# Layer 2 prologue: weight-unit high halves 2 to 5 move from ScalarE to VectorE, and the first two projection groups are evicted inside the normalisation loop

A Trainium2 kernel in raw Bass, reviewed for correctness before it was run.

## The reference

~~~python
import math
import jax, jax.numpy as jnp
from jax import lax
import numpy as np
D_MODEL = 1024
BATCH = 1
SEQ = 1024
DEPTH = 2
CHUNK = 64
EPS = 1e-6
NEG = -1e30
N_EVEN = (DEPTH + 1) // 2
N_ODD = DEPTH // 2
SSD_HEADS = 16
SSD_HEAD_DIM = 64
SSD_INNER = SSD_HEADS * SSD_HEAD_DIM
SSD_GROUPS = 2
SSD_HPG = SSD_HEADS // SSD_GROUPS
SSD_STATE = 128
SSD_GN = SSD_GROUPS * SSD_STATE
SSD_XBC = SSD_INNER + 2 * SSD_GN
SSD_CONV = 4
ML_HEADS = 4
ML_QK_DIM = 128
ML_V_DIM = 256
ML_QK = ML_HEADS * ML_QK_DIM
ML_INNER = ML_HEADS * ML_V_DIM
ML_CONV = 4
DA_HEADS = 8
DA_QK_DIM = 64
DA_V_DIM = 2 * DA_QK_DIM
DA_QK = DA_HEADS * 2 * DA_QK_DIM
DA_INNER = DA_HEADS * DA_V_DIM
Q_BLOCK = 128
ALIBI_SLOPES = tuple(2.0 ** (-8.0 * (h + 1) / DA_HEADS) for h in range(DA_HEADS))
AB_SIZES = (SSD_INNER, SSD_XBC, SSD_HEADS, ML_INNER, ML_QK, ML_QK, ML_INNER, ML_HEADS, ML_HEADS, ML_INNER)
AB_SPLITS = tuple(int(s) for s in np.cumsum(AB_SIZES)[:-1])
AB_COLS = int(sum(AB_SIZES))
AB_OUT = SSD_INNER + ML_INNER
C_SIZES = (DA_QK, DA_QK, DA_INNER, DA_INNER)
C_SPLITS = tuple(int(s) for s in np.cumsum(C_SIZES)[:-1])
C_COLS = int(sum(C_SIZES))
kernel_name = 'hybrid_ssd_mlstm_diffattn_chunk_causal'
def _f32(a):
    return a.astype(jnp.float32)
def _rms(x):
    return x * lax.rsqrt(jnp.mean(x * x, axis=-1, keepdims=True) + EPS)
def _rmsnorm(x, g):
    xf = _f32(x)
    return (_rms(xf) * _f32(g)).astype(x.dtype)
def _causal_conv(x, w, b):
    k = w.shape[0]
    c = x.shape[-1]
    y = lax.conv_general_dilated(x, w[:, None, :], window_strides=(1,), padding=[(k - 1, 0)],
                                 dimension_numbers=('NWC', 'WIO', 'NWC'), feature_group_count=c)
    return y + b
def _ssd(xbc, dt_raw, z, conv_w, conv_b, dt_bias, a_log, d_skip, norm_g):
    bsz, seqlen, _ = xbc.shape
    nc = seqlen // CHUNK
    xbc = jax.nn.silu(_causal_conv(xbc, conv_w, conv_b))
    xs, bm, cm = jnp.split(xbc, [SSD_INNER, SSD_INNER + SSD_GN], axis=-1)
    xs = xs.reshape(bsz, nc, CHUNK, SSD_GROUPS, SSD_HPG, SSD_HEAD_DIM)
    bm = bm.reshape(bsz, nc, CHUNK, SSD_GROUPS, SSD_STATE)
    cm = cm.reshape(bsz, nc, CHUNK, SSD_GROUPS, SSD_STATE)
    dt = jax.nn.softplus(dt_raw + dt_bias).reshape(bsz, nc, CHUNK, SSD_GROUPS, SSD_HPG)
    a = -jnp.exp(a_log).reshape(SSD_GROUPS, SSD_HPG)
    a_cs = jnp.cumsum(dt * a, axis=2)
    xdt = xs * dt[..., None]
    causal = jnp.tril(jnp.ones((CHUNK, CHUNK), dtype=bool))[None, None, :, :, None, None]
    seg = a_cs[:, :, :, None] - a_cs[:, :, None, :]
    decay = jnp.where(causal, jnp.exp(jnp.where(causal, seg, 0.0)), 0.0)
    cb = jnp.einsum('bclgn,bcsgn->bclsg', cm, bm)
    y_diag = jnp.einsum('bclsg,bclsgr,bcsgrp->bclgrp', cb, decay, xdt)
    def step(state, inp):
        xdt_c, b_c, c_c, acs_c = inp
        y_off = jnp.einsum('blgn,bgrpn->blgrp', c_c, state) * jnp.exp(acs_c)[..., None]
        to_end = jnp.exp(acs_c[:, -1:] - acs_c)
        new_state = state * jnp.exp(acs_c[:, -1])[..., None, None] + \
            jnp.einsum('blgn,blgr,blgrp->bgrpn', b_c, to_end, xdt_c)
        return new_state, y_off
    state0 = jnp.zeros((bsz, SSD_GROUPS, SSD_HPG, SSD_HEAD_DIM, SSD_STATE), jnp.float32)
    mv = lambda t: jnp.moveaxis(t, 1, 0)
    _, y_off = lax.scan(step, state0, (mv(xdt), mv(bm), mv(cm), mv(a_cs)))
    y = y_diag + jnp.moveaxis(y_off, 0, 1) + xs * d_skip.reshape(SSD_GROUPS, SSD_HPG)[:, :, None]
    y = y.reshape(bsz, seqlen, SSD_INNER) * jax.nn.silu(z)
    yg = _rms(y.reshape(bsz, seqlen, SSD_GROUPS, SSD_INNER // SSD_GROUPS))
    return yg.reshape(bsz, seqlen, SSD_INNER) * norm_g
def _mlstm(q, k, v, i_raw, f_raw, o_raw, z, conv_w, conv_b, i_bias, f_bias, norm_g):
    bsz, seqlen, _ = v.shape
    nc = seqlen // CHUNK
    qk = jax.nn.silu(_causal_conv(jnp.concatenate([q, k], axis=-1), conv_w, conv_b))
    q, k = jnp.split(qk, 2, axis=-1)
    q = q.reshape(bsz, nc, CHUNK, ML_HEADS, ML_QK_DIM)
    k = k.reshape(bsz, nc, CHUNK, ML_HEADS, ML_QK_DIM) * (ML_QK_DIM ** -0.5)
    v = v.reshape(bsz, nc, CHUNK, ML_HEADS, ML_V_DIM)
    ig = (i_raw + i_bias).reshape(bsz, nc, CHUNK, ML_HEADS)
    bcum = jnp.cumsum(jax.nn.log_sigmoid(f_raw + f_bias).reshape(bsz, nc, CHUNK, ML_HEADS), axis=2)
    causal = jnp.tril(jnp.ones((CHUNK, CHUNK), dtype=bool))[None, :, :, None]
    def step(carry, inp):
        c_mem, n_mem, m_prev = carry
        q_c, k_c, v_c, ig_c, b_c = inp
        d_log = jnp.where(causal, b_c[:, :, None] - b_c[:, None, :] + ig_c[:, None, :], NEG)
        inter_log = b_c + m_prev[:, None]
        m_t = jnp.maximum(inter_log, jnp.max(d_log, axis=2))
        w_intra = jnp.exp(d_log - m_t[:, :, None])
        w_inter = jnp.exp(inter_log - m_t)
        s = jnp.einsum('bthd,bshd->btsh', q_c, k_c) * w_intra
        num = jnp.einsum('btsh,bshv->bthv', s, v_c) + \
            w_inter[..., None] * jnp.einsum('bthd,bhdv->bthv', q_c, c_mem)
        den = jnp.sum(s, axis=2) + w_inter * jnp.einsum('bthd,bhd->bth', q_c, n_mem)
        h = num / jnp.maximum(jnp.abs(den), jnp.exp(-m_t))[..., None]
        b_end = b_c[:, -1]
        g_log = b_end[:, None] - b_c + ig_c
        m_new = jnp.maximum(b_end + m_prev, jnp.max(g_log, axis=1))
        g = jnp.exp(g_log - m_new[:, None])
        dec = jnp.exp(b_end + m_prev - m_new)
        c_new = dec[..., None, None] * c_mem + jnp.einsum('bsh,bshd,bshv->bhdv', g, k_c, v_c)
        n_new = dec[..., None] * n_mem + jnp.einsum('bsh,bshd->bhd', g, k_c)
        return (c_new, n_new, m_new), h
    carry0 = (jnp.zeros((bsz, ML_HEADS, ML_QK_DIM, ML_V_DIM), jnp.float32),
              jnp.zeros((bsz, ML_HEADS, ML_QK_DIM), jnp.float32),
              jnp.zeros((bsz, ML_HEADS), jnp.float32))
    mv = lambda t: jnp.moveaxis(t, 1, 0)
    _, h = lax.scan(step, carry0, (mv(q), mv(k), mv(v), mv(ig), mv(bcum)))
    h = jnp.moveaxis(h, 0, 1).reshape(bsz, seqlen, ML_HEADS, ML_V_DIM)
    h = h * jax.nn.sigmoid(o_raw).reshape(bsz, seqlen, ML_HEADS, ML_V_DIM)
    h = _rms(h).reshape(bsz, seqlen, ML_INNER) * norm_g
    return h * jax.nn.silu(z)
def _diff_attn(q, k, v, z, lam_q1, lam_k1, lam_q2, lam_k2, subln_g, lambda_init):
    bsz, seqlen, _ = q.shape
    q = q.reshape(bsz, seqlen, DA_HEADS, 2, DA_QK_DIM)
    k = k.reshape(bsz, seqlen, DA_HEADS, 2, DA_QK_DIM)
    v = v.reshape(bsz, seqlen, DA_HEADS, DA_V_DIM)
    lam = jnp.exp(jnp.sum(lam_q1 * lam_k1)) - jnp.exp(jnp.sum(lam_q2 * lam_k2)) + lambda_init
    slopes = jnp.asarray(ALIBI_SLOPES, jnp.float32)
    key_pos = jnp.arange(seqlen)
    key_chunk = key_pos // CHUNK
    nb = seqlen // Q_BLOCK
    qb = jnp.moveaxis(q.reshape(bsz, nb, Q_BLOCK, DA_HEADS, 2, DA_QK_DIM), 1, 0)
    scale = DA_QK_DIM ** -0.5
    def block(args):
        q_blk, blk = args
        q_pos = blk * Q_BLOCK + jnp.arange(Q_BLOCK)
        s = jnp.einsum('bqhjd,bkhjd->bhjqk', q_blk, k) * scale
        dist = jnp.abs(q_pos[:, None] - key_pos[None, :]).astype(jnp.float32)
        allowed = key_chunk[None, :] <= (q_pos // CHUNK)[:, None]
        s = s - (slopes[:, None, None] * dist)[None, :, None]
        p = jax.nn.softmax(jnp.where(allowed, s, -jnp.inf), axis=-1)
        a = p[:, :, 0] - lam * p[:, :, 1]
        return jnp.einsum('bhqk,bkhv->bqhv', a, v)
    o = lax.map(block, (qb, jnp.arange(nb)))
    o = jnp.moveaxis(o, 0, 1).reshape(bsz, seqlen, DA_HEADS, DA_V_DIM)
    o = _rms(o) * subln_g * (1.0 - lambda_init)
    return o.reshape(bsz, seqlen, DA_INNER) * jax.nn.silu(z)
def setup_inputs(seed: int = 0) -> dict:
    key = jax.random.key(seed)
    ks = jax.random.split(key, 24)
    nrm = lambda k, shape, sc: jax.random.normal(k, shape, jnp.float32) * sc
    u = jax.random.uniform(ks[5], (N_EVEN, SSD_HEADS), jnp.float32)
    dt0 = jnp.exp(u * (math.log(0.1) - math.log(0.001)) + math.log(0.001))
    return {
        'x': nrm(ks[0], (BATCH, SEQ, D_MODEL), 1.0),
        'ab_norm_g': 1.0 + nrm(ks[1], (N_EVEN, D_MODEL), 0.02),
        'ab_w_in': nrm(ks[2], (N_EVEN, D_MODEL, AB_COLS), D_MODEL ** -0.5),
        'ab_ssd_conv_w': nrm(ks[3], (N_EVEN, SSD_CONV, SSD_XBC), SSD_CONV ** -0.5),
        'ab_ssd_conv_b': nrm(ks[4], (N_EVEN, SSD_XBC), 0.01),
        'ab_dt_bias': dt0 + jnp.log(-jnp.expm1(-dt0)),
        'ab_a_log': jnp.log(jax.random.uniform(ks[6], (N_EVEN, SSD_HEADS), jnp.float32, 1.0, 16.0)),
        'ab_d_skip': 1.0 + nrm(ks[7], (N_EVEN, SSD_HEADS), 0.1),
        'ab_ssd_norm_g': 1.0 + nrm(ks[8], (N_EVEN, SSD_INNER), 0.02),
        'ab_ml_conv_w': nrm(ks[9], (N_EVEN, ML_CONV, 2 * ML_QK), ML_CONV ** -0.5),
        'ab_ml_conv_b': nrm(ks[10], (N_EVEN, 2 * ML_QK), 0.01),
        'ab_i_bias': nrm(ks[11], (N_EVEN, ML_HEADS), 0.1),
        'ab_f_bias': jnp.linspace(3.0, 6.0, ML_HEADS, dtype=jnp.float32)[None] + nrm(ks[12], (N_EVEN, ML_HEADS), 0.1),
        'ab_ml_norm_g': 1.0 + nrm(ks[13], (N_EVEN, ML_INNER), 0.02),
        'ab_w_out': nrm(ks[14], (N_EVEN, AB_OUT, D_MODEL), AB_OUT ** -0.5),
        'c_norm_g': 1.0 + nrm(ks[15], (N_ODD, D_MODEL), 0.02),
        'c_w_in': nrm(ks[16], (N_ODD, D_MODEL, C_COLS), D_MODEL ** -0.5),
        'c_lam_q1': nrm(ks[17], (N_ODD, DA_QK_DIM), 0.1),
        'c_lam_k1': nrm(ks[18], (N_ODD, DA_QK_DIM), 0.1),
        'c_lam_q2': nrm(ks[19], (N_ODD, DA_QK_DIM), 0.1),
        'c_lam_k2': nrm(ks[20], (N_ODD, DA_QK_DIM), 0.1),
        'c_subln_g': 1.0 + nrm(ks[21], (N_ODD, DA_V_DIM), 0.02),
        'c_w_out': nrm(ks[22], (N_ODD, DA_INNER, D_MODEL), DA_INNER ** -0.5),
        'final_norm_g': 1.0 + nrm(ks[23], (D_MODEL,), 0.02),
    }
def reference(x, ab_norm_g, ab_w_in, ab_ssd_conv_w, ab_ssd_conv_b, ab_dt_bias, ab_a_log, ab_d_skip,
              ab_ssd_norm_g, ab_ml_conv_w, ab_ml_conv_b, ab_i_bias, ab_f_bias, ab_ml_norm_g, ab_w_out,
              c_norm_g, c_w_in, c_lam_q1, c_lam_k1, c_lam_q2, c_lam_k2, c_subln_g, c_w_out,
              final_norm_g):
    for layer in range(DEPTH):
        if layer % 2 == 0:
            i = layer // 2
            h = _f32(_rmsnorm(x, ab_norm_g[i]))
            proj = h @ _f32(ab_w_in[i])
            z_a, xbc, dt_raw, z_b, q, k, v, ig, fg, og = jnp.split(proj, AB_SPLITS, axis=-1)
            y_a = _ssd(xbc, dt_raw, z_a, _f32(ab_ssd_conv_w[i]), _f32(ab_ssd_conv_b[i]), _f32(ab_dt_bias[i]),
                       _f32(ab_a_log[i]), _f32(ab_d_skip[i]), _f32(ab_ssd_norm_g[i]))
            y_b = _mlstm(q, k, v, ig, fg, og, z_b, _f32(ab_ml_conv_w[i]), _f32(ab_ml_conv_b[i]),
                         _f32(ab_i_bias[i]), _f32(ab_f_bias[i]), _f32(ab_ml_norm_g[i]))
            y = jnp.concatenate([y_a, y_b], axis=-1) @ _f32(ab_w_out[i])
        else:
            i = layer // 2
            h = _f32(_rmsnorm(x, c_norm_g[i]))
            proj = h @ _f32(c_w_in[i])
            q, k, v, z = jnp.split(proj, C_SPLITS, axis=-1)
            lambda_init = 0.8 - 0.6 * math.exp(-0.3 * layer)
            y_c = _diff_attn(q, k, v, z, _f32(c_lam_q1[i]), _f32(c_lam_k1[i]), _f32(c_lam_q2[i]),
                             _f32(c_lam_k2[i]), _f32(c_subln_g[i]), lambda_init)
            y = y_c @ _f32(c_w_out[i])
        x = x + y.astype(x.dtype)
    return _rmsnorm(x, final_norm_g)
_drawn_inputs = setup_inputs
def setup_inputs(seed=0):
    import zlib
    import numpy as np
    out = dict(_drawn_inputs(seed))
    spreads = {}
    factors = {'ab_ssd_conv_b': 6.856,
     'ab_ssd_norm_g': 5.0,
     'ab_ml_conv_b': 8.0,
     'ab_i_bias': 8.0,
     'ab_ml_norm_g': 7.642,
     'c_norm_g': 5.3,
     'c_lam_q1': 3.461,
     'c_lam_k1': 7.145,
     'c_lam_q2': 7.974,
     'c_lam_k2': 8.0,
     'c_subln_g': 8.0,
     'final_norm_g': 2.911}
    for name, (base, spread) in spreads.items():
        noise = np.random.default_rng([zlib.crc32(name.encode()), seed]).standard_normal(out[name].shape)
        drawn = base * np.exp(spread * noise) if base else spread * noise
        out[name] = __import__('jax').numpy.asarray(drawn.astype(out[name].dtype))
    for name, factor in factors.items():
        out[name] = (out[name] * factor).astype(out[name].dtype)
    return out
~~~

## The kernel before

This version passed the check below.

Parts that the change does not touch are left out, as marked.

~~~python
from contextlib import ExitStack
import numpy as np
import concourse.bass as bass
from concourse import mybir
F32 = mybir.dt.float32
F32R = mybir.dt.float32r
BF16 = mybir.dt.bfloat16
ALU = mybir.AluOpType
ACT = mybir.ActivationFunctionType
AX = mybir.AxisListType
P = 128
SEQ = 1024
D = 1024
TILES = SEQ // P
KT = D // P
BLK = 512
EPS = 1e-6
MASKED = -1e30
SSD_HEADS, SSD_DIM, SSD_STATE, SSD_GROUPS = 16, 64, 128, 2
SSD_INNER = SSD_HEADS * SSD_DIM
SSD_XBC = SSD_INNER + 2 * SSD_GROUPS * SSD_STATE
ML_HEADS, ML_QK, ML_V = 4, 128, 256
ML_INNER = ML_HEADS * ML_V
CONV = 4
GATES = SSD_HEADS + 2 * ML_HEADS
DECAYS = SSD_HEADS + ML_HEADS
XBC_T = SSD_XBC // P
QK_T = 2 * ML_HEADS * ML_QK // P
FEAT_T = XBC_T + QK_T
AB_OUT_T = (SSD_INNER + ML_INNER) // P
DA_HEADS, DA_QK, DA_V = 8, 64, 128
C_ZA = 0
C_XBC = C_ZA + SSD_INNER
C_DT = C_XBC + SSD_XBC
C_ZB = C_DT + SSD_HEADS
C_Q = C_ZB + ML_INNER
C_K = C_Q + ML_HEADS * ML_QK
C_V = C_K + ML_HEADS * ML_QK
C_IG = C_V + ML_INNER
C_OG = C_IG + 2 * ML_HEADS
# ... lines 41 to 52 left out
class Part:
    def __init__(self, nc, ctx, tag):
        self.nc, self.ctx, self.tag = nc, ctx, tag
    def sb(self, name, shape, dt=F32):
        return self.ctx.enter_context(self.nc.sbuf_tensor(f"{self.tag}_{name}", shape, dt))
    def ps(self, name, shape, dt=F32):
        return self.ctx.enter_context(self.nc.psum_tensor(f"{self.tag}_{name}", shape, dt))
    def sem(self, name):
        return self.nc.alloc_semaphore(f"{self.tag}_{name}")
# ... lines 62 to 72 left out
def projection(nc, tag, x, w_in, rows, feat_cols, feat_out, tok_blocks, tok_out, conv=False, gate_out=None):
# ... lines 74 to 77 left out
    with ExitStack() as ctx:
# ... lines 79 to 85 left out
        XIN = 4
# ... lines 87 to 95 left out
        EARLY = TILES // 2
        BEHIND = ((4, 5), (6,), (7,), ())
# ... lines 98 to 109 left out
        FIRST_ORDER = [0, 2, 4, 6, 1, 3, 5, 7]
        FIRST = 4
# ... lines 112 to 204 left out
        def _(gp):
# ... lines 206 to 211 left out
            for t in range(TILES):
                r = rstd[t % 2][:, :]
                gp.wait_ge(squared, t + 1)
                if t >= 2:
                    gp.wait_ge(*((diag_ok, t - 1) if t - 2 < EARLY else (normed, t - 1 - EARLY)))
                gp.tensor_scalar(r, sumsq[t % 2][:, :], 1.0 / D, EPS, ALU.mult, ALU.add).then_inc(mean_ok, 1)
                gp.wait_ge(mean_ok, t + 1)
# ... lines 219 to 230 left out
        def _(act):
# ... lines 232 to 261 left out
            if conv:
                def feature_block(b, order=range(8)):
                    for f in range(4):
                        for s in (0, 1):
                            o = 2 * f + s
                            act.wait_ge(full, b * 8 + (order.index(o) + 1))
                            nc.scalar.copy(c_raw[f % 2][:, CONV - 1 + s * BLK:CONV - 1 + (s + 1) * BLK],
                                           bank[o][:, :]).then_inc(conv_in, 1)
# ... lines 270 to 274 left out
            for b in range(0 if not conv else nf, nb):
                func = ACT.Copy if b < nf else tok_blocks[b - nf][1]
                for o in range(8):
                    k = b - (nf if conv else 0)
                    act.wait_ge(full, 8 * b + (FIRST_ORDER.index(o) if b == 0 else o) + 1)
                    act.wait_ge(stored[o % 4], 16 * (2 * k + o // 4))
                    nc.scalar.activation(stage[o % 4][:, :], bank[o][:, :], func).then_inc(staged, 1)
# ... lines 282 to 286 left out
        def _(dve):
# ... lines 288 to 322 left out
            def split_block(n, par, prior):
                dve.wait_ge(w_landed[par], prior * 16 + 16 * par)
                if not isinstance(n, int) or n >= 2:
                    dve.wait_ge(full, (n - 1) * 8)
                dve.tensor_copy(w_hi[par][:, :, :], w_raw[par][:, :, :]).then_inc(hi_ok, 1)
                dve.wait_ge(hi_ok, n + FIRST)
# ... lines 329 to 359 left out
        def _(pe):
            def transpose_tile(t):
                pe.wait_ge(*((diag_ok, t + 1) if t < EARLY else (normed, t - EARLY + 1)))
                if t == 1:
                    pe.wait_ge(cols_ok, 1)
# ... lines 365 to 379 left out
            def feature_output(par, o):
                f, s = o // 2, o % 2
                fs, ts = slice(f * P, (f + 1) * P), slice(s * BLK, (s + 1) * BLK)
                products(bank[o][:, :], [pair for k in range(KT) for pair in (
                    (w_hi[par][:, k, fs], h_hi[:, k, ts]), (w_hi[par][:, k, fs], h_lo[:, k, ts]),
                    (w_lo[par][:, k, fs], h_hi[:, k, ts]))]).then_inc(full, 1)
            def feature_block(n, par, prior):
                pe.wait_ge(split, n + FIRST)
# ... lines 388 to 390 left out
            def token_block(n, par, prior):
                pe.wait_ge(split, n + FIRST)
                for o in range(8):
# ... lines 394 to 400 left out
                    products(bank[o][:, :], [pair for k in range(KT) for pair in (
                        (h_hi[:, k, ts], w_hi[par][:, k, :]), (h_hi[:, k, ts], w_lo[par][:, k, :]),
                        (h_lo[:, k, ts], w_hi[par][:, k, :]))]).then_inc(full, 1)
            transpose_tile(0)
            pe.wait_ge(rows_in, 16 * len(rows))
# ... lines 406 to 430 left out
T_DT, T_DA, T_EACS, T_NACS, T_U, T_EMT = 0, 16, 32, 48, 64, 68
T_ALL = 72
# ... lines 433 to 439 left out
OUT_QT = 4
# ... lines 441 to 444 left out
def scan_gates(nc, keep, gate_rows, dt_bias, a_log, i_bias, f_bias, feat, tok, chunk, load_consts):
    with ExitStack() as ctx:
# ... lines 447 to 468 left out
        ones = m.sb("ones", [P, P])
        table, maxrows, ident, tri = keep["table"], keep["maxrows"], keep["ident"], keep["tri"]
        p_raw = m.ps("p_raw", [P, 512])
        p_vec = m.ps("p_vec", [P, 512])
# ... lines 473 to 489 left out
        MAXIMA_DONE = 27 + 2 * TILES
# ... lines 491 to 503 left out
        def _(gp):
            n = 0
            gp.memset(ident[:, :], 0.0).then_inc(pool_ok, 1)
            gp.memset(keep["ident_bf"][:, :], 0.0).then_inc(pool_ok, 1)
            gp.memset(ones[:, :], 1.0).then_inc(pool_ok, 1)
            gp.memset(tri[:, :], 1.0).then_inc(pool_ok, 1)
            gp.memset(keep["later"][:, :], 0.0).then_inc(pool_ok, 1)
            gp.memset(keep["head_row"][:, :, :], 1.0).then_inc(pool_ok, 1)
            gp.memset(ones_row[:, :], 1.0).then_inc(pool_ok, 1)
            gp.memset(m_prev[:, :], 0.0).then_inc(pool_ok, 1)
            gp.memset(keep["half"][:, :], -0.5).then_inc(pool_ok, 1)
            gp.wait_ge(pool_ok, 9)
            for t in (ident, keep["ident_bf"]):
                gp.affine_select(out=t[:, :], in_=t[:, :], compare_op=ALU.not_equal, fill=1.0, base=0,
                                 pattern=[[-1, P]], channel_multiplier=1).then_inc(pool_ok, 1)
            gp.affine_select(out=tri[:, :], in_=tri[:, :], compare_op=ALU.is_ge, fill=0.0, base=0,
                             pattern=[[1, P]], channel_multiplier=-1).then_inc(pool_ok, 1)
            gp.affine_select(out=keep["later"][:, :], in_=keep["later"][:, :], compare_op=ALU.is_ge, fill=MASKED,
                             base=0, pattern=[[1, P]], channel_multiplier=-1).then_inc(pool_ok, 1)
            gp.affine_select(out=keep["head_row"][:, :, :], in_=keep["head_row"][:, :, :], compare_op=ALU.is_equal,
                             fill=0.0, base=0, pattern=[[1, ML_HEADS], [0, P]],
                             channel_multiplier=-1).then_inc(pool_ok, 1)
# ... lines 526 to 625 left out
def scan_chunks(nc, keep, yT, feat, tok, chunk, w_out, w_ahead):
    VW = ML_V + 1
    HG = SSD_HEADS // SSD_GROUPS
    XS, BT, CT, QT, KTL = 0, 8, 10, 12, 16
    with ExitStack() as ctx:
# ... lines 631 to 658 left out
        gcols = m.sb("gcols", [P, AB_OUT_T])
        ident, ident_bf, tri, later = keep["ident"], keep["ident_bf"], keep["tri"], keep["later"]
        head_row, half, table, maxrows = keep["head_row"], keep["half"], keep["table"], keep["maxrows"]
        ps = m.ps("ps", [P, 8, 512])
        names = """drow_T cols_T cols_ok drow_ok v_ones zero_ok g_ok mr_ok
# ... lines 664 to 668 left out
        S = {n: m.sem(n) for n in names}
# ... lines 670 to 672 left out
        TURNS = ((2, 3), (0, 1))
# ... lines 674 to 1004 left out
def out_projection(nc, tag, yT, x, w_out, w_ahead, x1):
    HALF = D // 2
    QT, Q = OUT_QT, AB_OUT_T // OUT_QT
    PIECES = 2 * Q
    with ExitStack() as ctx:
# ... lines 1010 to 1018 left out
        S = {n: m.sem(n) for n in "a_yhi a_whi d_ylo d_wlo p_part d_x1 x_landed x1_stored".split()}
# ... lines 1020 to 1074 left out
        def _(pe):
            for i in range(PIECES):
# ... lines 1077 to 1079 left out
                for t in range(TILES):
                    if t % 4 == 0:
                        pe.wait_ge(S["d_ylo"], 2 * i + t // 4 + 1)
                    if j and q == 0:
                        pe.wait_ge(S["d_x1"], t + 1)
                    for k in range(QT):
                        h, l = y_hi[i % 2][:, t, k, :], y_lo[i % 2][:, t, k, :]
                        pe.matmul(ps[:, t, :], h, wh[:, k, :], start=(q == 0 and k == 0), stop=False)
                        pe.matmul(ps[:, t, :], h, wl[:, k, :], start=False, stop=False)
                        mm = pe.matmul(ps[:, t, :], l, wh[:, k, :], start=False, stop=(q == Q - 1 and k == QT - 1))
                    mm.then_inc(S["p_part"], 1)
UNITS_RING = 6
W_RAW = 2
def layer2(nc, x1, norm_g, w_in, lams, subln_g, w_out, final_g, yt_dram, z_dram, out):
    LAMBDA_INIT = 0.8 - 0.6 * float(np.exp(-0.3))
    SCALE = DA_QK ** -0.5
    H = DA_HEADS
    SLOPES = [2.0 ** (-8.0 * (h + 1) / H) for h in range(H)]
    N = TILES * H
    F = DA_QK
# ... lines 1100 to 1103 left out
    U_PROJ = len(units)
# ... lines 1105 to 1115 left out
    G = len(groups)
    group_of = {g: i for i, g in enumerate(groups)}
    qk_upto = [sum(kind in "qk" for kind, _, _ in groups[:i + 1]) for i in range(G)]
    def units_in(g):
        kind, a, _ = groups[g]
        return [unit_of[("v", 4 * a + f)] for f in range(4)] if kind == "v" else [unit_of[(kind, a)]]
    last_use = {u: max(g for g in range(G) if u in units_in(g)) for u in range(U_PROJ)}
    PRE = 2
    quota = {-1: 20} | {n: q for h, q in enumerate((12, 6, 6, 8, 12, 6, 4, 6)) for n in range(8 * h, 8 * h + 8)}
    quota |= {n: 9 if n < N - 3 else 0 for n in range(N - TILES, N)}
    plan, at = {}, PRE * KT
    for n in range(-1, N):
        a = quota[n] * 3 // 4
        plan[n] = ((at, min(at + a, G * KT)), (min(at + a, G * KT), min(at + quota[n], G * KT)))
        at = min(at + quota[n], G * KT)
    assert at == G * KT
    ended = {n: [[g for g in range(G) if a < (g + 1) * KT <= b] for a, b in plan[n]] for n in plan}
    ended[-2] = [[], list(range(PRE))]
    end_slot = {g: (n, i) for n in ended for i in (0, 1) for g in ended[n][i]}
    for n in range(N):
        t, h = n % TILES, n // TILES
# ... lines 1137 to 1139 left out
    split_slot = {}
    for u in range(UNITS_RING, U_PROJ + UNITS_RING):
        n, i = end_slot[last_use[u - UNITS_RING]]
        split_slot[u] = max(n + i, split_slot.get(u - 1, -1))
    for v in (0, 1):
        assert unit_of[("v", 4 * v)] % UNITS_RING + 4 <= UNITS_RING
    BATCH = 4
    OUT_ORDER = (0, 1, 2, 3, 6, 7, 5, 4)
    at_upto = [sum(n % TILES // 4 + 1 for n in range(m)) for m in range(N + 1)]
    with ExitStack() as ctx:
# ... lines 1150 to 1153 left out
        w_raw = [m.sb(f"w_raw{i}", [P, SEQ]) for i in range(W_RAW)]
        w_hi = m.sb("w_hi", [P, UNITS_RING, D], F32R)
        w_lo = m.sb("w_lo", [P, UNITS_RING, D], F32R)
        q_hi = [m.sb(f"q_hi{i}", [P, SEQ], F32R) for i in (0, 1)]
        q_lo = [m.sb(f"q_lo{i}", [P, SEQ], F32R) for i in (0, 1)]
# ... lines 1159 to 1185 left out
        XIN = 4
# ... lines 1187 to 1199 left out
        EARLY = TILES // 2
        BEHIND = {0: (4, 5), 1: (6, 7)}
        names = """rows_in x_landed0 x_landed1 x_landed2 x_landed3 w_landed0 w_landed1 const_in pool_ok iota_ok dist_ok
                   rows_T cols_ok squared mean_ok rstd_ok diag_ok normed x_T hf_ok hhi_ok h_ok
                   w_high l_wlo full a_fe d_fe lam_sum lam_exp lam_ok
                   p_s p_at p_o p_yT d_t d_rc d_coef d_a d_o d_mean d_yT a_p a_at a_ss l_rstd l_yn y_stored0 y_stored1 z_stored
                   yz_landed0 yz_landed1 yz_landed2 yz_landed3 d_yg a_yghi d_yglo p_unit p_c res_in fin_in d_x2 a_fss d_fmean l_frstd fin_ok d_res
                   out_stored""".split()
        S = {n: m.sem(n) for n in names}
        score = [ps[:, 2 * j:2 * j + 2, :].rearrange("p b n -> p (b n)") for j in (0, 1)]
        b4 = lambda b: ps[:, b, :].rearrange("p (a t) -> p a t", a=4)
        proj_w = lambda t, u: t[:, u % UNITS_RING, :].rearrange("p (k c) -> p k c", c=P)
        out_w = lambda t, u: t[:, u % UNITS_RING, :].rearrange("p (k c) -> p k c", c=BLK)
        bank_of = lambda g: 6 + g % 2
        block = ctx.enter_context(nc.Block())
        @block.sync
        def _(sp):
# ... lines 1217 to 1264 left out
            load_unit(7)
            loads = {n: [u + W_RAW for u in split_slot if split_slot[u] == n and u + W_RAW < len(units)] for n in range(-1, N + 2)}
            def store_turned(b):
                sp.wait_ge(S["d_yT"], b + 1)
                sp.dma_start(yt_dram[b // 2, :, (b % 2) * BLK:(b % 2 + 1) * BLK], yst[:, b % 2, :]
                             ).then_inc(S[f"y_stored{b % 2}"], 16)
            for n in range(-1, N + 2):
                for u in loads.get(n, ()):
                    load_unit(u)
                if n >= 6 and (n - 6) % BATCH == 0:
                    store_turned((n - 6) // BATCH)
                done = ended.get(n, [[], []])[0] + ended.get(n - 1, [[], []])[1]
                for g in done:
                    if groups[g][0] == "z" and groups[g][2] == 1:
                        sp.wait_ge(S["a_fe"], g + 1)
                        sp.dma_start(z_dram[groups[g][1], :, :], fin[:, :]).then_inc(S["z_stored"], 16)
# ... lines 1281 to 1306 left out
        def _(gp):
            def low_unit(u):
                w = u % UNITS_RING
                gp.wait_ge(S["w_high"], u + 1)
                gp.tensor_tensor(w_lo[:, w, :], w_raw[u % W_RAW][:, :], w_hi[:, w, :].bitcast(F32),
# ... lines 1312 to 1318 left out
            for t in range(TILES):
                r = rstd[t % 2][:, :]
                gp.wait_ge(S["squared"], t + 1)
                if t >= 2:
                    gp.wait_ge(*((S["diag_ok"], t - 1) if t - 2 < EARLY else (S["normed"], t - 1 - EARLY)))
                gp.tensor_scalar(r, sumsq[t % 2][:, :], 1.0 / D, EPS, ALU.mult, ALU.add).then_inc(S["mean_ok"], 1)
                gp.wait_ge(S["mean_ok"], t + 1)
                gp.tensor_tensor(r, r, half[:, 0:1], ALU.pow).then_inc(S["rstd_ok"], 1)
                if t < EARLY:
                    gp.wait_ge(S["rstd_ok"], t + 1)
                    if t >= 2:
                        gp.wait_ge(S["x_T"], 2 * (t - 1))
                    gp.tensor_tensor(diag[t % 2], ident[:, :], r.broadcast_to([P, P]), ALU.mult).then_inc(S["diag_ok"], 1)
                if t == 1:
                    low_unit(0)
                if t >= 3 and t < TILES - 1:
                    low_unit(t - 2)
            for u in range(5, UNITS_RING):
                low_unit(u)
            gp.iota(neg_dist[:, :], pattern=[[-1, SEQ]], base=SEQ - P, channel_multiplier=1,
# ... lines 1339 to 1350 left out
            for n in range(-1, N + 2):
                if n >= 5 and (n - 5) % BATCH == 0:
                    norm((n - 5) // BATCH)
                for u in split_slot:
                    if split_slot[u] == n:
                        low_unit(u)
            for u in range(U_PROJ + UNITS_RING, len(units)):
                low_unit(u)
            for i in range(TILES):
# ... lines 1360 to 1362 left out
        def _(act):
# ... lines 1364 to 1374 left out
            def high(t):
                for s in (0, 1):
                    act.wait_ge(S["hf_ok"], t * 2 + (s + 1))
                    nc.scalar.copy(h_hi[:, 4 * s:4 * s + 4, t * P:(t + 1) * P], h_f[t % 2][s]).then_inc(S["hhi_ok"], 1)
            def high_unit(u, after=None):
                act.wait_ge(S[f"w_landed{u % W_RAW}"], 16 * (u // W_RAW + 1))
                if u >= UNITS_RING:
                    if u - UNITS_RING < U_PROJ:
                        act.wait_ge(S["full"], last_use[u - UNITS_RING] + 1)
                    else:
                        act.wait_ge(S["p_unit"], u - UNITS_RING - U_PROJ + 1)
                nc.scalar.copy(w_hi[:, u % UNITS_RING, :], w_raw[u % W_RAW][:, :]).then_inc(S["w_high"], 1)
            def keep(g):
                kind, a, s = groups[g]
                act.wait_ge(S["full"], g + 1)
                c = slice(s * BLK, (s + 1) * BLK)
                src = ps[:, bank_of(g), :]
# ... lines 1392 to 1404 left out
                    e = nc.scalar.activation(fin[:, c], src, ACT.Silu)
                e.then_inc(S["a_fe"], 1)
            def softmax(n):
                W = (n % TILES + 1) * P
                act.wait_ge(S["d_t"], 2 * n + 2)
                if n >= 2:
                    act.wait_ge(S["d_coef"], n - 1)
                for j, s in ((0, s0[n % 2]), (1, s1[n % 2])):
                    nc.scalar.activation(s[:, 0:W], s[:, 0:W], ACT.Exp, bias=nm[n % 2][:, j:j + 1], scale=-1.0,
                                         accum_out=sm[n % 2][:, j:j + 1]).then_inc(S["a_p"], 1)
            def evict(n):
                t = n % TILES
                if n:
                    act.wait_ge(S["p_o"], n)
                for b in range(t // 4 + 1):
                    w = min(4, t + 1 - 4 * b)
                    act.wait_ge(S["p_at"], at_upto[n] + b + 1)
                    nc.scalar.copy(aT[:, 4 * b:4 * b + w, :], b4(4 + b)[:, 0:w, :]).then_inc(S["a_at"], 1)
            def head_square(n):
                b, i = divmod(n, BATCH)
                act.wait_ge(S["d_o"], n + 1)
                if n >= 2:
                    act.wait_ge(S["a_ss"], n - 1)
                if i == 0 and b >= 2:
                    act.wait_ge(S["l_yn"], b - 1)
                nc.scalar.activation(squares[n % 2][:, :], y4[:, b % 2, i, :], ACT.Square,
                                     accum_out=rs[b % 2][:, i:i + 1]).then_inc(S["a_ss"], 1)
            def high_gated(h):
                act.wait_ge(S["full"], G)
                act.wait_ge(S["d_yg"], h + 1)
                nc.scalar.copy(h_hi[:, h, :], yg[h % 2]).then_inc(S["a_yghi"], 1)
            square(0)
            square(1)
            high_unit(0)
            high(0)
            for t in range(2, EARLY):
                square(t)
                high(t - 1)
            high_unit(1)
            high(EARLY - 1)
            for t in range(EARLY, TILES):
                square(t)
                scale(t)
                if t > EARLY:
                    high(t - 1)
                high_unit(t - 2)
            high(TILES - 1)
            act.wait_ge(S["lam_sum"], 2)
            nc.scalar.activation(lam2[:, :], lam2[:, :], ACT.Exp).then_inc(S["lam_exp"], 1)
            for n in range(-1, N + 2):
                for g in ended.get(n - 1, [[], []])[1]:
                    keep(g)
                if 0 <= n - 2 < N:
                    head_square(n - 2)
                if 0 <= n - 1 < N:
                    evict(n - 1)
                if n + 1 < N:
                    softmax(n + 1)
                for g in ended.get(n, [[], []])[0]:
                    keep(g)
                if n >= N:
                    high_gated(n - N)
            for h in range(2, H):
                high_gated(h)
            for u in range(U_PROJ + UNITS_RING, len(units)):
                high_unit(u)
            for j in (0, 1):
                for i, t in enumerate(OUT_ORDER):
                    act.wait_ge(S["d_x2"], TILES * j + i + 1)
                    if i >= 4:
                        act.wait_ge(S["a_fss"], TILES * j + i - 3)
                    nc.scalar.activation(sq_out[i % 4][:, j * BLK:(j + 1) * BLK], x2[t][:, j * BLK:(j + 1) * BLK], ACT.Square,
                                         accum_out=fss[:, j, i:i + 1]).then_inc(S["a_fss"], 1)
        @block.vector
        def _(dve):
            def gained(t):
                for s in (0, 1):
                    dve.wait_ge(S["x_T"], t * 2 + (s + 1))
                    if t >= 2:
                        dve.wait_ge(S["h_ok"], 2 * (t - 1))
                    dve.tensor_tensor(h_f[t % 2][s], b4(t_bank[t % 2][s]), last(cols[:, 4 * s:4 * s + 4], P), ALU.mult
                                      ).then_inc(S["hf_ok"], 1)
            def low(t):
                ts = slice(t * P, (t + 1) * P)
                for s in (0, 1):
                    dve.wait_ge(S["hhi_ok"], t * 2 + (s + 1))
                    dve.tensor_tensor(h_lo[:, 4 * s:4 * s + 4, ts], h_f[t % 2][s],
                                      h_hi[:, 4 * s:4 * s + 4, ts].bitcast(F32), ALU.subtract).then_inc(S["h_ok"], 1)
            def keep_low(g):
                kind, a, s = groups[g]
                if kind not in "qk":
                    return
                dve.wait_ge(S["a_fe"], g + 1)
                c = slice(s * BLK, (s + 1) * BLK)
                if kind == "q":
                    e = dve.scalar_tensor_tensor(out=q_lo[a % 2][:, c], in0=ps[:, bank_of(g), :], scalar=SCALE / SLOPES[a],
                                                 in1=q_hi[a % 2][:, c].bitcast(F32), op0=ALU.mult, op1=ALU.subtract)
                else:
                    e = dve.tensor_tensor(k_lo[a % 2][:, c], ps[:, bank_of(g), :], k_hi[a % 2][:, c].bitcast(F32),
                                          ALU.subtract)
                e.then_inc(S["d_fe"], 1)
            def high_unit(u):
                dve.wait_ge(S[f"w_landed{u % W_RAW}"], 16 * (u // W_RAW + 1))
                dve.wait_ge(S["full"], last_use[u - UNITS_RING] + 1)
                dve.tensor_copy(w_hi[:, u % UNITS_RING, :], w_raw[u % W_RAW][:, :]).then_inc(S["w_high"], 1)
            def maxima(n):
                h, t = divmod(n, TILES)
                W = (t + 1) * P
                if n >= 2:
                    dve.wait_ge(S["d_a"], n - 1)
                    dve.wait_ge(S["p_at"], at_upto[n - 1])
                dve.wait_ge(S["p_s"], n + 1)
                for j, s in ((0, s0[n % 2]), (1, s1[n % 2])):
                    dve.tensor_tensor_reduce(s[:, 0:W], score[j][:, 0:W], neg_dist[:, SEQ - W:SEQ], -SLOPES[h], 3e38,
                                             ALU.add, ALU.min, nm[n % 2][:, j:j + 1]).then_inc(S["d_t"], 1)
            def combine(n):
                W = (n % TILES + 1) * P
                b = n % 2
                dve.wait_ge(S["a_p"], 2 * n + 2)
                if n >= 4:
                    dve.wait_ge(S["d_o"], n - 3)
                dve.reciprocal(rc[n % 4][:, :], sm[b][:, :]).then_inc(S["d_rc"], 1)
                dve.wait_ge(S["d_rc"], n + 1)
                dve.scalar_tensor_tensor(out=coef[b][:, :], in0=sm[b][:, 0:1], scalar=neg_lam[:, 0:1],
                                         in1=rc[n % 4][:, 1:2], op0=ALU.mult, op1=ALU.mult).then_inc(S["d_coef"], 1)
                dve.wait_ge(S["d_coef"], n + 1)
                dve.scalar_tensor_tensor(out=s0[b][:, 0:W], in0=s1[b][:, 0:W], scalar=coef[b][:, 0:1],
                                         in1=s0[b][:, 0:W], op0=ALU.mult, op1=ALU.add).then_inc(S["d_a"], 1)
            def over_sum(n):
                b, i = divmod(n, BATCH)
                dve.wait_ge(S["p_o"], n + 1)
                if i == 0 and b >= 2:
                    dve.wait_ge(S["p_yT"], b - 1)
                dve.tensor_scalar(y4[:, b % 2, i, :], ps[:, 5, 0:DA_V], rc[n % 4][:, 0:1], None, ALU.mult).then_inc(S["d_o"], 1)
            def head_means(b):
                dve.wait_ge(S["a_ss"], BATCH * (b + 1))
                dve.tensor_scalar(rs[b % 2][:, :], rs[b % 2][:, :], 1.0 / DA_V, EPS, ALU.mult, ALU.add).then_inc(S["d_mean"], 1)
            def turned(b):
                dve.wait_ge(S["p_yT"], b + 1)
                if b >= 2:
                    dve.wait_ge(S[f"y_stored{b % 2}"], 16 * (b // 2))
                dve.tensor_scalar(yst[:, b % 2, :], ps[:, 4, :], g_col[:, 0:1], None, ALU.mult).then_inc(S["d_yT"], 1)
            def gate(h):
                y, z = yz_in[h % 4]
                dve.wait_ge(S[f"yz_landed{h % 4}"], 32 * (h // 4 + 1))
                dve.wait_ge(*((S["d_a"], N - 1 + h) if h < 2 else (S["d_yglo"], h - 1)))
                dve.tensor_tensor(yg[h % 2], y[:, :].bitcast(F32), z[:, :].bitcast(F32), ALU.mult).then_inc(S["d_yg"], 1)
            def gate_low(h):
                dve.wait_ge(S["a_yghi"], h + 1)
                dve.tensor_tensor(h_lo[:, h, :], yg[h % 2], h_hi[:, h, :].bitcast(F32), ALU.subtract).then_inc(S["d_yglo"], 1)
            dve.wait_ge(S["rows_T"], 1)
            dve.tensor_copy(cols[:, :], ps[:, 5, 0:KT]).then_inc(S["cols_ok"], 1)
            dve.wait_ge(S["cols_ok"], 1)
            gained(0)
            for t in range(1, EARLY):
                gained(t)
                low(t - 1)
            low(EARLY - 1)
            for t in range(EARLY, TILES):
                gained(t)
                low(t)
            dve.wait_ge(S["const_in"], 16 * 5)
            for i in (0, 1):
                dve.tensor_tensor_reduce(lam_w[:, i, :], lam_in[:, 2 * i, :], lam_in[:, 2 * i + 1, :], 1.0, 0.0,
                                         ALU.mult, ALU.add, lam2[:, i:i + 1]).then_inc(S["lam_sum"], 1)
            dve.wait_ge(S["iota_ok"], 1)
            dve.scalar_tensor_tensor(out=neg_dist[:, :], in0=neg_dist[:, :], scalar=-1.0, in1=neg_dist[:, :], op0=ALU.mult,
                                     op1=ALU.min).then_inc(S["dist_ok"], 1)
            dve.wait_ge(S["lam_exp"], 1)
            dve.tensor_tensor(neg_lam[:, :], lam2[:, 1:2], lam2[:, 0:1], ALU.subtract).then_inc(S["lam_ok"], 1)
            dve.wait_ge(S["lam_ok"], 1)
            dve.tensor_scalar(neg_lam[:, :], neg_lam[:, :], -LAMBDA_INIT, None, ALU.add).then_inc(S["lam_ok"], 1)
            dve.wait_ge(S["lam_ok"], 2)
            dve.wait_ge(S["iota_ok"], 3)
            for n in range(-1, N + 1):
                for g in ended.get(n - 1, [[], []])[1]:
                    keep_low(g)
                if n + 1 < N:
                    maxima(n + 1)
                if n >= 6 and (n - 6) % BATCH == 0:
                    turned((n - 6) // BATCH)
                if 0 <= n < N:
                    combine(n)
                for g in ended.get(n, [[], []])[0]:
                    keep_low(g)
                if n >= 5 and (n - 5) % BATCH == 0:
                    head_means((n - 5) // BATCH)
                if 0 <= n - 1 < N:
                    over_sum(n - 1)
                for u in split_slot:
                    if split_slot[u] == n:
                        high_unit(u)
                if n == N - 2:
                    gate(0)
                if n == N - 1:
                    gate(1)
                if n == N:
                    gate_low(0)
            head_means(2 * H - 1)
            gate_low(1)
            gate(2)
            turned(2 * H - 1)
            for h in range(3, H):
                gate(h)
                gate_low(h - 1)
            gate_low(H - 1)
            dve.wait_ge(S["fin_in"], 16)
            dve.tensor_scalar(fin[:, :], fin[:, :], float(D) ** 0.5, None, ALU.mult).then_inc(S["fin_ok"], 1)
            def out_half(j, i):
                t, c = OUT_ORDER[i], slice(j * BLK, (j + 1) * BLK)
                dve.wait_ge(S["p_c"], TILES * j + i + 1)
                dve.tensor_tensor(x2[t][:, c], ps[:, t, :], x2[t][:, c], ALU.add).then_inc(S["d_x2"], 1)
            def final(i):
                t = OUT_ORDER[i]
                dve.wait_ge(S["a_fss"], TILES + i + 1)
                dve.tensor_scalar(fs[:, i:i + 1], fss[:, 0, i:i + 1], fss[:, 1, i:i + 1], D * EPS, ALU.add, ALU.add
                                  ).then_inc(S["d_fmean"], 1)
                dve.wait_ge(S["l_frstd"], i + 1)
                dve.wait_ge(S["fin_ok"], 1)
                dve.scalar_tensor_tensor(out=x2[t], in0=x2[t], scalar=fs[:, i:i + 1], in1=fin[:, :],
                                         op0=ALU.mult, op1=ALU.mult).then_inc(S["d_res"], 1)
# ... lines 1626 to 1634 left out
        def _(pe):
            def transpose_tile(t):
                pe.wait_ge(*((S["diag_ok"], t + 1) if t < EARLY else (S["normed"], t - EARLY + 1)))
                if t >= 2:
                    pe.wait_ge(S["hf_ok"], (t - 1) * 2)
                for s in (0, 1):
                    for k in range(4):
                        o = ps[:, t_bank[t % 2][s], k * P:(k + 1) * P]
                        part = x_in[t % XIN][:, (4 * s + k) * P:(4 * s + k + 1) * P]
                        if t < EARLY:
                            mm = pe.matmul(o, part, diag[t % 2], start=True, stop=True)
                        else:
                            mm = pe.transpose(o, part, ident[:, :])
                    mm.then_inc(S["x_T"], 1)
            def step(i):
# ... lines 1650 to 1652 left out
                if k == 0:
                    pe.wait_ge(S["l_wlo"], max(units_in(g)) + 1)
                    if g == 0:
                        pe.wait_ge(S["h_ok"], TILES)
                    elif kind != "v" and b == 1 or kind == "v" and b >= 4:
                        pe.wait_ge(S["h_ok"], 2 * TILES)
                    if g >= 2:
# ... lines 1660 to 1663 left out
                if kind == "v":
                    u = units_in(g)[0] % UNITS_RING
                    ts, ks = slice(b * P, (b + 1) * P), slice(k * P, (k + 1) * P)
                    pairs = ((h_hi[:, k, ts], w_hi[:, u:u + 4, ks]), (h_hi[:, k, ts], w_lo[:, u:u + 4, ks]),
# ... lines 1668 to 1673 left out
                for q, (x, y) in enumerate(pairs):
                    mm = pe.matmul(o, x, y, start=(k == 0 and q == 0), stop=(k == KT - 1 and q == 2))
                if k == KT - 1:
                    mm.then_inc(S["full"], 1)
            def scores(n):
                h, t = divmod(n, TILES)
                W = (t + 1) * P
# ... lines 1681 to 1726 left out
            pe.transpose(ps[:, 5, 0:KT], row_in[0:KT, :], ident[0:KT, 0:KT]).then_inc(S["rows_T"], 1)
            for t in range(1, EARLY):
                transpose_tile(t)
            for g in range(PRE):
                for i in range(g * KT, (g + 1) * KT):
                    step(i)
                for t in BEHIND[g]:
                    transpose_tile(t)
            for n in range(-1, N + 1):
# ... lines 1736 to 1740 left out
                if n + 1 < N:
                    scores(n + 1)
                if n >= 6 and (n - 6) % BATCH == 0:
                    turn_out((n - 6) // BATCH)
                if n >= 0:
                    for i in range(*plan.get(n, ((0, 0), (0, 0)))[0]):
                        step(i)
                if 0 <= n - 1 < N:
                    values(n - 1)
                for i in range(*plan.get(n, ((0, 0), (0, 0)))[1]):
                    step(i)
            def out_step(j, t, k):
# ... lines 1753 to 1783 left out
def hybrid(nc, x, ab_norm_g, ab_w_in, ab_ssd_conv_w, ab_ssd_conv_b, ab_dt_bias, ab_a_log, ab_d_skip, ab_ssd_norm_g,
           ab_ml_conv_w, ab_ml_conv_b, ab_i_bias, ab_f_bias, ab_ml_norm_g, ab_w_out, c_norm_g, c_w_in, c_lam_q1,
           c_lam_k1, c_lam_q2, c_lam_k2, c_subln_g, c_w_out, final_norm_g, out):
    def scratch(name, shape):
        return nc.dram_tensor(name, shape, F32, kind="Internal").ap()
# ... lines 1789 to 1801 left out
    with ExitStack() as outer:
# ... lines 1803 to 1807 left out
        with ExitStack() as ctx:
            ctx.enter_context(nc.cleanup_on_exit())
            m = Part(nc, ctx, "k")
            keep = dict(table=m.sb("table", [P, TILES, T_ALL]), maxrows=m.sb("maxrows", [ML_HEADS, TILES, 2, P]),
                        ident=m.sb("ident", [P, P]), ident_bf=m.sb("ident_bf", [P, P], BF16), tri=m.sb("tri", [P, P]),
                        later=m.sb("later", [P, P], BF16), head_row=m.sb("head_row", [ML_HEADS, ML_HEADS, P]),
# ... lines 1814 to 1819 left out
            def load_consts(sp):
                sp.dma_start(chunk["drow"][:, :], ab_d_skip).then_inc(chunk["const_in"], 16)
                half_rows = AB_OUT_T // 2
                for i, g in enumerate((ab_ssd_norm_g, ab_ml_norm_g)):
                    sp.dma_start(chunk["row_in"][i * half_rows:(i + 1) * half_rows, :], rows(g)
                                 ).then_inc(chunk["const_in"], 16)
            scan_gates(nc, keep, gates, ab_dt_bias, ab_a_log, ab_i_bias, ab_f_bias, feat0, tok0, chunk, load_consts)
            scan_chunks(nc, keep, yT, feat0, tok0, chunk, ab_w_out[0], w_ahead)
        out_projection(nc, "o", yT, x_in, ab_w_out[0], w_ahead, x1)
    layer2(nc, x1, rows(c_norm_g), c_w_in[0], [c_lam_q1, c_lam_k1, c_lam_q2, c_lam_k2], c_subln_g, c_w_out[0],
           final_norm_g.rearrange("(a n) -> a n", a=1), scratch("yt1", [DA_HEADS, DA_V, SEQ]),
           scratch("z1", [DA_HEADS, DA_V, SEQ]), out[0])
_INS = ['x', 'ab_norm_g', 'ab_w_in', 'ab_ssd_conv_w', 'ab_ssd_conv_b', 'ab_dt_bias', 'ab_a_log', 'ab_d_skip',
# ... lines 1833 to 1835 left out
def kernel(**inputs):
# ... lines 1837 to 1840 left out
    for name in _INS:
        a = np.ascontiguousarray(inputs[name])
        arrays[f"in_{name}"] = a
        args.append(nc.dram_tensor(f"in_{name}", a.shape, mybir.dt.from_np(a.dtype), kind="ExternalInput").ap())
    args.append(nc.dram_tensor("out_0", (1, SEQ, D), F32, kind="ExternalOutput").ap())
# ... lines 1846 to 1849 left out
~~~

## The change

The prologue of `layer2` loads ScalarE heavily: it squares and scales the late tiles, rounds the transposed activations and also rounds weight units 2 to 5 to their high halves. The change gives those four roundings to VectorE, whose `high_unit` now skips the `full` wait for units that fill the ring the first time. ScalarE uses the freed time to evict groups 0 and 1 (`keep`, with `keep_low` on VectorE) as soon as PE finishes them. The main loops skip their first-trip eviction, since that work is already done.

~~~diff
--- before.py
+++ after.py
@@ -1446,14 +1446,15 @@
                 square(t)
                 scale(t)
                 if t > EARLY:
                     high(t - 1)
-                high_unit(t - 2)
+                    if t - 1 - EARLY < PRE:
+                        keep(t - 1 - EARLY)
             high(TILES - 1)
             act.wait_ge(S["lam_sum"], 2)
             nc.scalar.activation(lam2[:, :], lam2[:, :], ACT.Exp).then_inc(S["lam_exp"], 1)
             for n in range(-1, N + 2):
-                for g in ended.get(n - 1, [[], []])[1]:
+                for g in ended.get(n - 1, [[], []])[1] if n >= 0 else ():
                     keep(g)
                 if 0 <= n - 2 < N:
                     head_square(n - 2)
                 if 0 <= n - 1 < N:
@@ -1504,9 +1505,10 @@
                                           ALU.subtract)
                 e.then_inc(S["d_fe"], 1)
             def high_unit(u):
                 dve.wait_ge(S[f"w_landed{u % W_RAW}"], 16 * (u // W_RAW + 1))
-                dve.wait_ge(S["full"], last_use[u - UNITS_RING] + 1)
+                if u >= UNITS_RING:
+                    dve.wait_ge(S["full"], last_use[u - UNITS_RING] + 1)
                 dve.tensor_copy(w_hi[:, u % UNITS_RING, :], w_raw[u % W_RAW][:, :]).then_inc(S["w_high"], 1)
             def maxima(n):
                 h, t = divmod(n, TILES)
                 W = (t + 1) * P
@@ -1562,8 +1564,11 @@
             low(EARLY - 1)
             for t in range(EARLY, TILES):
                 gained(t)
                 low(t)
+                if t > EARLY and t - 1 - EARLY < PRE:
+                    keep_low(t - 1 - EARLY)
+                high_unit(t - 2)
             dve.wait_ge(S["const_in"], 16 * 5)
             for i in (0, 1):
                 dve.tensor_tensor_reduce(lam_w[:, i, :], lam_in[:, 2 * i, :], lam_in[:, 2 * i + 1, :], 1.0, 0.0,
                                          ALU.mult, ALU.add, lam2[:, i:i + 1]).then_inc(S["lam_sum"], 1)
@@ -1576,9 +1581,9 @@
             dve.tensor_scalar(neg_lam[:, :], neg_lam[:, :], -LAMBDA_INIT, None, ALU.add).then_inc(S["lam_ok"], 1)
             dve.wait_ge(S["lam_ok"], 2)
             dve.wait_ge(S["iota_ok"], 3)
             for n in range(-1, N + 1):
-                for g in ended.get(n - 1, [[], []])[1]:
+                for g in ended.get(n - 1, [[], []])[1] if n >= 0 else ():
                     keep_low(g)
                 if n + 1 < N:
                     maxima(n + 1)
                 if n >= 6 and (n - 6) % BATCH == 0:
~~~

## The check

The check is the build for the chip, then a run in the instruction-level simulator with its race detector on. The run must end, and the outputs must be finite and agree with the reference within bounds. The ways it can end:

A. it passes
B. a data race: two accesses to the same memory (SBUF, PSUM or DRAM) that nothing orders, a PSUM bank conflict among them
C. a semaphore race: a wait that different increments can meet, or an increment or clear that is not ordered with a wait and can change what the wait sees
D. deadlock or hang: instructions wait on each other for ever, whether the build finds the cycle, the simulator stops, or the run times out
E. NaN or inf turns up in an output or on the way
F. wrong values: finite, but they differ from the reference by more than the check allows
G. a read of memory that was never written or still holds another tile's data, or an access out of bounds
H. the build refuses the kernel: no space, an operand or instruction that the hardware rules do not allow, or a check of the builder such as low-precision accumulation
I. the chip stops the program with an error

## The review, before the run

The riskiest point is the new position of `high_unit(t - 2)` in VectorE's program order, because GpSimd consumes units 2 to 4 inside the loop that makes the row statistics.

**Order per engine for tiles 4 and 5, after the change**
- GpSimd (unchanged) at t=4 makes rstd(4). Then `if t >= 3 and t < TILES - 1: low_unit(t - 2)` runs `low_unit(2)`, which waits `gp.wait_ge(S["w_high"], u + 1)`, that is `w_high >= 3`. Only after that does t=5 make rstd(5) and raise `rstd_ok` to 6.
- ScalarE gives `w_high` only two increments in the prologue, from `high_unit(0)` and `high_unit(1)`. At t=4 it runs `square(4)`, `scale(4)`. At t=5 it runs `square(5)`, `scale(5)`, `high(4)`, `keep(0)`.
- VectorE at t=4 runs `gained(4)`, `low(4)`, then `high_unit(2)`, which would be the third `w_high` increment.

**The waits**
- `low(4)` waits `dve.wait_ge(S["hhi_ok"], t * 2 + (s + 1))`, that is 9 and then 10. `high(0)` to `high(3)` give 8, so the ninth comes from `high(4)`.
- `high(4)` stands behind `scale(5)` in ScalarE's in-order stream.
- The body of `scale` is not shown. It must apply the rstd of tile 5, which only GpSimd makes, and `normed` (which PE waits on from tile 4) has no other visible producer. So it has to wait for `rstd_ok >= 6`.
- rstd(5) stands behind `low_unit(2)` in GpSimd's stream.

This closes a ring: GpSimd `low_unit(2)` → VectorE `high_unit(2)` → VectorE `low(4)` → ScalarE `high(4)` → ScalarE `scale(5)` → GpSimd rstd(5) → GpSimd `low_unit(2)`. No semaphore in it has another source that does not stand behind these waits. `w_high` stays at 2, `hhi_ok` at 8 and `rstd_ok` at 5. The Trainium skill's "Debugging Trainium Hangs" names an unsatisfiable set of semaphore waits as a main cause of a kernel-level hang.

In the old order ScalarE ran `high_unit(2)` at the end of t=4, before `scale(5)`, so `low_unit(2)` was satisfied in time. Units 3 and 4 have the same ring one and two tiles later. Unit 5 escapes it, because GpSimd takes `low_unit(5)` after its loop.

**Other places checked**
- `w_high` from two engines: VectorE's first increment follows `hhi_ok >= 9`, hence ScalarE's `high_unit(1)`. The counts cannot be met out of order.
- `w_landed` values: unit 2 waits for 32 on `w_landed0` and unit 3 for 32 on `w_landed1`, as before.
- Skipping `full` when `u < UNITS_RING` is right, since those slots have no earlier user and `last_use[u - UNITS_RING]` would be a missing key.
- `keep(0)` needs `full >= 1`. PE's group 0 needs `h_ok >= 8` and the low halves made earlier, so it adds no cycle of its own.
- `keep(1)` needs `full >= 2`. PE reaches group 1 after `transpose_tile(4)` and `transpose_tile(5)`, which need `scale(5)`, earlier on ScalarE than `keep(1)`. This is safe by itself.
- Each of groups 0 and 1 is evicted once: `ended[-2]` is skipped by `if n >= 0` on both engines, so `a_fe` and `d_fe` keep their totals.
- Banks: `bank_of` gives 6 and 7 to groups 0 and 1, and `keep_low` waits for `a_fe`, so the two readers are ordered.
- Numerics: the same fp32 to F32R copy runs on another engine with the same shapes. There is no new uninitialised read and no new allocation.

The place that deserves the least trust is `high_unit(t - 2)` after `low(t)` on VectorE, against GpSimd's unmoved `low_unit(t - 2)`.

Chances: A 4%, B 1%, C 2%, D 90%, E 0.5%, F 1%, G 0.5%, H 0.5%, I 0.5%.

Forecast: D

## The result

The version deadlocked.

~~~text
DeadlockException: Deadlock detected!
simulate(): machine quiescent with 13 timeline(s) still parked — deadlock:
  core 0 I-6474: parked on SemWait { wait: SyncWait { sync_type: semaphore, id: 123, ant_name: Some("a_l_wlo"), wait_mode: sem_ge_imm, wait_value: Some(3), wait_reg: None }, receive_overhead_ns: 0 }
  core 0 I-6720: parked on SemWait { wait: SyncWait { sync_type: semaphore, id: 122, ant_name: Some("a_w_high"), wait_mode: sem_ge_imm, wait_value: Some(3), wait_reg: None }, receive_overhead_ns: 35 }
  core 0 I-6722: parked on DeviceAcquire { device: Engine { engine: Pool, component: WAIT_STAGE }, role: OTHER, parts: DeviceParts { mask: 65535, mode: 0 } }
  core 0 I-6943: parked on SemWait { wait: SyncWait { sync_type: semaphore, id: 115, ant_name: Some("a_rstd_ok"), wait_mode: sem_ge_imm, wait_value: Some(6), wait_reg: None }, receive_overhead_ns: 8 }
  core 0 I-6945: parked on DeviceAcquire { device: Engine { engine: Activation, component: WAIT_STAGE }, role: OTHER, parts: DeviceParts { mask: 65535, mode: 0 } }
  core 0 I-6947: parked on DeviceAcquire { device: Engine { engine: Activation, component: WAIT_STAGE }, role: OTHER, parts: DeviceParts { mask: 65535, mode: 0 } }
  core 0 I-6949: parked on DeviceAcquire { device: Engine { engine: Activation, component: WAIT_STAGE }, role: OTHER, parts: DeviceParts { mask: 65535, mode: 0 } }
  core 0 I-6952: parked on DeviceAcquire { device: Engine { engine: Activation, component: WAIT_STAGE }, role: OTHER, parts: DeviceParts { mask: 65535, mode: 0 } }
  core 0 I-7981: parked on SemWait { wait: SyncWait { sync_type: semaphore, id: 120, ant_name: Some("a_hhi_ok"), wait_mode: sem_ge_imm, wait_value: Some(9), wait_reg: None }, receive_overhead_ns: 7 }
  core 0 I-7983: parked on DeviceAcquire { device: Engine { engine: DVE, component: WAIT_STAGE }, role: OTHER, parts: DeviceParts { mask: 65535, mode: 0 } }
  core 0 I-7985: parked on DeviceAcquire { device: Engine { engine: DVE, component: WAIT_STAGE }, role: OTHER, parts: DeviceParts { mask: 65535, mode: 0 } }
  core 0 I-7987: parked on DeviceAcquire { device: Engine { engine: DVE, component: WAIT_STAGE }, role: OTHER, parts: DeviceParts { mask: 65535, mode: 0 } }
  core 0 I-9368: parked on SemWait { wait: SyncWait { sync_type: semaphore, id: 117, ant_name: Some("a_normed"), wait_mode: sem_ge_imm, wait_value: Some(2), wait_reg: None }, receive_overhead_ns: 12 }
  Core 0: ACT waits for PL, PL waits for ACT.
  The program has branches, so an instruction said to be still to come may never run.
[cut]
~~~

## The repair

A later version passed the same check. Against the failing version:

~~~diff
--- before.py
+++ after.py
@@ -1325,20 +1325,22 @@
                 gp.wait_ge(S["mean_ok"], t + 1)
                 gp.tensor_tensor(r, r, half[:, 0:1], ALU.pow).then_inc(S["rstd_ok"], 1)
                 if t < EARLY:
                     gp.wait_ge(S["rstd_ok"], t + 1)
                     if t >= 2:
                         gp.wait_ge(S["x_T"], 2 * (t - 1))
                     gp.tensor_tensor(diag[t % 2], ident[:, :], r.broadcast_to([P, P]), ALU.mult).then_inc(S["diag_ok"], 1)
                 if t == 1:
                     low_unit(0)
-                if t >= 3 and t < TILES - 1:
-                    low_unit(t - 2)
+                if t == 3:
+                    low_unit(1)
+                if t > EARLY:
+                    low_unit(t - 3)
             for u in range(5, UNITS_RING):
                 low_unit(u)
             gp.iota(neg_dist[:, :], pattern=[[-1, SEQ]], base=SEQ - P, channel_multiplier=1,
                     allow_small_or_imprecise_dtypes=True).then_inc(S["iota_ok"], 1)
             gp.wait_ge(S["dist_ok"], 1)
             gp.affine_select(out=neg_dist[:, SEQ - 64:SEQ], in_=neg_dist[:, SEQ - 64:SEQ], compare_op=ALU.is_ge,
                              fill=MASKED, base=-64, pattern=[[0, 64]], channel_multiplier=1).then_inc(S["iota_ok"], 1)
             gp.wait_ge(S["const_in"], 16 * 5)
             gp.tensor_scalar(g_col[:, :], g_col[:, :], 1.0 - LAMBDA_INIT, None, ALU.mult).then_inc(S["iota_ok"], 1)
@@ -1558,22 +1560,22 @@
             dve.tensor_copy(cols[:, :], ps[:, 5, 0:KT]).then_inc(S["cols_ok"], 1)
             dve.wait_ge(S["cols_ok"], 1)
             gained(0)
             for t in range(1, EARLY):
                 gained(t)
                 low(t - 1)
             low(EARLY - 1)
             for t in range(EARLY, TILES):
                 gained(t)
+                high_unit(t - 2)
                 low(t)
                 if t > EARLY and t - 1 - EARLY < PRE:
                     keep_low(t - 1 - EARLY)
-                high_unit(t - 2)
             dve.wait_ge(S["const_in"], 16 * 5)
             for i in (0, 1):
                 dve.tensor_tensor_reduce(lam_w[:, i, :], lam_in[:, 2 * i, :], lam_in[:, 2 * i + 1, :], 1.0, 0.0,
                                          ALU.mult, ALU.add, lam2[:, i:i + 1]).then_inc(S["lam_sum"], 1)
             dve.wait_ge(S["iota_ok"], 1)
             dve.scalar_tensor_tensor(out=neg_dist[:, :], in0=neg_dist[:, :], scalar=-1.0, in1=neg_dist[:, :], op0=ALU.mult,
                                      op1=ALU.min).then_inc(S["dist_ok"], 1)
             dve.wait_ge(S["lam_exp"], 1)
             dve.tensor_tensor(neg_lam[:, :], lam2[:, 1:2], lam2[:, 0:1], ALU.subtract).then_inc(S["lam_ok"], 1)
~~~

## Which parts matter

Each of these was run through the same check:

- only the part of the repair at lines 1334 to 1335 (from `if t >= 3 and t < TILES - 1:`) of the failing version: passed the check
- only the part of the repair at lines 1567 to 1567 (from `low(t)`) of the failing version: failed with a data race ("RaceCondition: Single-core race (core 0) / READ(a_w_raw0) without proper synchronization with prior op WRITE(a_w_raw0) that updates a_w_landed0 to 48, but this READ only waited on a_w_landed0 >= 32 since its last clear or decrement (105 increments before that are not counted). The prior op is SDMA packets on HWDGE queue of SP (qSPDynamicHW) engines 0,1,2,3,4,5,6,7,8,9,10,11,12,13,14,15 (#198 on engine 0). / Prior Instruction I-6474 :  SP DMACopy wait:S[a_l_wlo]>=3 out=[dt.float32@a_w_raw0_set:[[1024, 128], [128, 8], [1, 128]]] in=[dt.float32@in_c_w_in_se")
- only the part of the repair at lines 1570 to 1570 (from `high_unit(t - 2)`) of the failing version: deadlocked, as before

## Why

The fault is an ordering ring over three engines. Its lines are `high_unit(t - 2)` placed after `low(t)` on VectorE and the unmoved GpSimd lines `if t >= 3 and t < TILES - 1:` / `low_unit(t - 2)`.

**Order in each engine**
- GpSimd: at t=4 it makes rstd(4), then runs `low_unit(2)`, which waits `gp.wait_ge(S["w_high"], u + 1)`, that is 3. Rstd(5), the sixth `rstd_ok`, stands behind it.
- ScalarE: `high_unit(0)` and `high_unit(1)` raise `w_high` to 2. `high(0)` to `high(3)` raise `hhi_ok` to 8. At t=5 come `square(5)`, `scale(5)`, then `high(4)`.
- VectorE: at t=4 comes `gained(4)`, then `low(4)`, which waits `hhi_ok` 9, then `high_unit(2)`, the third `w_high`.

So GpSimd waits for VectorE's `high_unit(2)`. That is held behind `low(4)`, which waits for ScalarE's `high(4)`. That is held behind a wait for `rstd_ok` 6, which GpSimd has yet to raise.

The parked waits show each link: `a_w_high` at 3, `a_hhi_ok` at 9, `a_rstd_ok` at 6. Two more are bystanders. `a_normed` at 2 is PE in `transpose_tile(5)`, and `a_l_wlo` at 3 is the SP copy that waits for the third low half. The `DeviceAcquire` entries queue behind parked instructions.

The line `Core 0: ACT waits for PL, PL waits for ACT.` names only ACT and PL. VectorE's place in the ring comes from its own parked wait and from code order. ScalarE does have later `high_unit` calls that would also raise `w_high`, which may be why ACT is named; the text does not settle it.

**Which repair lines matter**
The GpSimd hunk alone passed, so it is enough by itself. `low_unit(1)` stays at t=3. From t=5, `low_unit(t - 3)` runs, so `low_unit(2)` follows rstd(5). ScalarE can then finish `scale(5)` and `high(4)`, VectorE `low(4)` and `high_unit(2)`. The later trips hold too: `low_unit(3)` follows rstd(6), and `low_unit(4)` follows rstd(7). This changes the real order. It does not silence the check.

The two VectorE hunks form one move, `high_unit(t - 2)` ahead of `low(t)`, and the passing run without them shows they are not needed. Neither passes alone:
- The added call alone makes `high_unit(t - 2)` run twice per trip. SP copy I-6474, parked in the deadlock, is now issued, so `low_unit(2)` got through. The run then fails on a read of `w_raw0` that waited only for `w_landed0` 32 while the reload brings it to 48. The value 32 is the wait of `high_unit(2)`, so the second copy fits. The extra `w_high` increments could also release a GpSimd `low_unit` too early. The printed text is cut before it names the reader, but both come from the duplicate.
- The removal alone leaves no engine to round units 2 to 5 before the loop, so `w_high` stays at 2 and the run deadlocks.

Both VectorE hunks together with the old GpSimd order: not run. By reading, `high_unit(2)` would then stand behind `gained(4)` and no longer behind `low(4)`; `gained(4)` depends on rstd(4) and not on rstd(5), so that ring would open too. Groups and bodies left out keep this from being certain.

## On a chip

A chip would hang as well: the three engines wait on semaphores that only instructions behind those waits can raise. This rests on the code's order and on the Trainium skill's page "PSUM — Partial Sum Buffer", which calls the ScalarE, VectorE and GpSimdE queues strict FIFO; no run on a chip is shown.

## The review in hindsight

The forecast was right, and the parked waits, `w_high` for 3, `hhi_ok` for 9 and `rstd_ok` for 6, agree with the stuck values it gave: 2, 8 and 5. The message does not print the values themselves.

The deciding step was to lay the three programs side by side at t=4 and t=5. It followed the consumer that the change had left alone, GpSimd's `low_unit(2)`, to what stood behind it, rstd(5). It then asked what stood in front of the moved producer on VectorE, `low(4)`.

The body of `scale` was not printed. The review inferred its wait from `normed` having no other visible producer, said so, and the parked `a_rstd_ok` at 6 agrees.

No real flaw shows. The review also placed the same ring for units 3 and 4; the run stopped at the first ring, so that part was not tested by itself, though the repair's shift by one trip covers those units too.

## What to carry to other kernels

When work moves from one in-order engine to another, list what now stands ahead of it on the new engine and what stands behind each consumer's wait. A semaphore's total can stay right while its increment arrives behind an instruction that needs the waiter's own later output. Follow the chain trip by trip until it ends at an increment already issued, and look at consumers the change left alone: here moving the consumer one trip later was enough. A half-applied move is a fault of its own: here the added copy alone raced, and the removal alone deadlocked.
